# A change to a kernel

A Trainium2 kernel in raw Bass. Each change is traced through the code before it is run; then its result is given, and at the end why.

## The inputs

From the reference program:

~~~python
D_MODEL = 1024
BATCH = 1
SEQ = 256
DEPTH = 2
GRID_W = 64
N_HEADS = 16
HEAD_DIM = D_MODEL // N_HEADS
MAX_WIN_ROWS = 8
WIN_COLS = 16
COL_QBLOCK = 16
COL_BAND = COL_QBLOCK + WIN_COLS
NEG_INF = -1e30
CONV_WIDTH = 3
PEER_HEADS = 8
PEER_N_KEYS = 128
PEER_N_EXPERTS = PEER_N_KEYS * PEER_N_KEYS
PEER_TOPK = 16
PEER_KEY_DIM = 256
PEER_HALF_DIM = PEER_KEY_DIM // 2
PEER_TOK_CHUNK = 128
N_MIXERS = 2
RMS_EPS = 1e-6
HEAD_DIM_2 = 64
ROPE_THETA = 10000.0
NORM_EPS = 1e-6
Q_BLOCK = 128
NEG_INF_2 = -1e30
FORCE_SELECT = 1e9
NSA_HEADS = 8
NSA_KV_GROUPS = 2
NSA_HEADS_PER_GROUP = NSA_HEADS // NSA_KV_GROUPS
NSA_CMP_LEN = 32
NSA_CMP_STRIDE = 16
NSA_SEL_LEN = 64
NSA_SEL_TOPK = 16
NSA_WINDOW = 512
NSA_BRANCHES = 3
MOBA_HEADS = 8
MOBA_BLOCK = 256
MOBA_TOPK = 3
MEM_LEN = 256
MEM_HEADS = 4
RET_HEADS = 4
RET_QK_DIM = D_MODEL // RET_HEADS
RET_V_DIM = 2 * D_MODEL // RET_HEADS
RET_CHUNK = 128
NSA_Q_W = NSA_HEADS * HEAD_DIM_2
NSA_KV_W = NSA_KV_GROUPS * HEAD_DIM_2
def setup_inputs(seed=0):
    out = dict(first_inputs(seed))
    for name, value in second_inputs(seed + 1).items():
        if name != "x":
            out[name + "_2"] = value
    return out
def setup_inputs(seed=0):
    import zlib
    import numpy as np
    out = dict(_drawn_inputs(seed))
    spreads = {}
    factors = {'norm_ffn': 4.047,
     'l0_norm_g_2': 8.0,
     'l0_nsa_gate_b_2': 8.0,
     'l0_cmp_pe_k_2': 8.0,
     'l0_cmp_pe_v_2': 3.538,
     'l1_norm_g_2': 2.773,
     'l1_w_mem_kv_2': 3.07,
     'mem_norm_g_2': 8.0,
     'final_norm_g_2': 2.791}
    for name, (base, spread) in spreads.items():
        noise = np.random.default_rng([zlib.crc32(name.encode()), seed]).standard_normal(out[name].shape)
        drawn = base * np.exp(spread * noise) if base else spread * noise
        out[name] = jnp.asarray(drawn.astype(out[name].dtype))
    for name, factor in factors.items():
        out[name] = (out[name] * factor).astype(out[name].dtype)
    return out
~~~

## The kernel

This version passes the check below. Parts that the changes do not touch are left out, as marked.

~~~python
import math
from contextlib import ExitStack
import numpy as np
import concourse.bass as bass
from concourse import mybir
F32 = mybir.dt.float32
F32R = mybir.dt.float32r
BF16 = mybir.dt.bfloat16
U32 = mybir.dt.uint32
I32 = mybir.dt.int32
ALU = mybir.AluOpType
ACT = mybir.ActivationFunctionType
AX = mybir.AxisListType.X
P = 128
SEQ, D = 256, 1024
TT = SEQ // P
KT = D // P
CHUNK = 512
# ... lines 19 to 22 left out
NA_HEADS, HEAD = 16, 64
PEER_HEADS, N_KEYS, TOPK = 8, 128, 16
HP = 2 * PEER_HEADS
HK = PEER_HEADS * TOPK
NSA_HEADS, NSA_GROUPS = 8, 2
CMP_LEN, CMP_STRIDE = 32, 16
N_CMP = (SEQ - CMP_LEN) // CMP_STRIDE + 1
MOBA_HEADS, MEM_HEADS = 8, 4
RET_HEADS, RET_QK, RET_V = 4, 256, 512
# ... lines 32 to 47 left out
ARENA = 32768
L_QT, L_KT, L_V, L_BIAS, L_O, L_OT = 0, 2048, 4096, 6144, 14336, 16384
P_LOW = 16384
P_QT, P_SC, P_KEYS, P_TOP = P_LOW, P_LOW + 4096, P_LOW + 8192, P_LOW + 10240
# ... lines 52 to 58 left out
O_PROJ, O_ROPED, O_T = 0, 13312, 17408
O_DECAY = 22016
O_YT = O_ROPED
UNIT = 1024
# ... lines 63 to 75 stand in the diff
        self.at = {}
        self.bank, self.turn, self.own = [], [], []
        self.filled, self.told = [0] * 8, [0] * 8
        self.next = {ring: 0 for ring in self.RINGS}
    def add(self, name, count=1, own=True, ring="all"):
        for _ in range(count):
            b = self.RINGS[ring][self.next[ring] % len(self.RINGS[ring])]
            self.next[ring] += 1
            self.at.setdefault(name, []).append(len(self.bank))
# ... lines 85 to 135 left out
def build(nc, d, out):
    ctx = ExitStack()
    with ctx:
# ... lines 139 to 141 left out
        def sem(name):
            if name not in sems:
                sems[name] = ctx.enter_context(nc.semaphore(name))
            return sems[name]
        place_at = [(nc.sbuf_base + 63) // 64 * 64]
        def place(name, shape, dt=F32, at=None):
            size = math.prod(shape[1:]) * (2 if dt == BF16 else 4)
            if at is None:
                at = place_at[0]
                place_at[0] += (size + 63) // 64 * 64
            place_of[name] = at
            return nc.alloc_sbuf_tensor_at(name, list(shape), dt, offset=at)
        place_of = {}
        resid = place("resid", [P, TT, D])
        xh, xl = place("xh", [P, KT, SEQ], F32R), place("xl", [P, KT, SEQ], F32R)
# ... lines 157 to 163 stand in the diff
        iota = place("iota", [P, TOPK])
        convw = place("convw", [P, KT, 3])
        pos_i = place("pos_i", [P, TT], I32)
        gate_b = place("gate_b", [P, 24])
        pe_k = place("pe_k", [P, CMP_LEN])
        pe_v = place("pe_v", [P, CMP_LEN])
        w2k = place("w2k", [P, 2, HEAD])
        w2v = place("w2v", [P, HEAD])
        ret_stats = place("ret_stats", [P, RET_HEADS * TT, 2])
        bn = place("bn", [P, 6])
        assert place_at[0] <= nc.sbuf_usable_end, (place_at[0], nc.sbuf_usable_end)
        def parts(name, words, tiles):
            size = tiles * SEQ
            return [place(f"{name}_{p}", [P, tiles, SEQ], F32R, place_of["arena"] + 4 * (words + k * size))
                    for k, p in enumerate("hl")]
        na_out = parts("na_out", L_OT, KT)
        conv_out = parts("conv_out", C_YT, KT)
        mem_in_T = parts("mem_in", E_T, KT)
        ev_out = parts("ev_out", E_YT, EVEN_OUT // P)
# ... lines 183 to 198 stand in the diff
        def view(off, *shape):
            n = math.prod(shape)
            names = "abcd"[:len(shape)]
            v = arena[:, off:off + n]
# ... lines 203 to 206 left out
        def aux_view(off, *shape):
            n = math.prod(shape)
            names = "abcd"[:len(shape)]
            v = aux[:, off:off + n]
# ... lines 211 to 217 left out
        def weight(name, w, cols, order=None):
            first_unit[name], chunk_end[name] = len(units), []
            for c in order or range(-(-cols // CHUNK)):
                c0 = c * CHUNK
# ... lines 222 to 274 left out
        def bank(j):
            return banks[J.bank[j]]
        filled = [sem(f"bank{b}_filled") for b in range(8)]
        read = [sem(f"bank{b}_read") for b in range(8)]
        def wait_filled(eng, j):
            if j in unit_of:
                eng.wait_ge(units_used, unit_of[j])
# ... lines 282 to 289 left out
        const_loaded = sem("const_loaded")
        N_CONST = 12
        norm_loaded = sem("identity_and_gains_loaded")
        x_loaded = sem("x_loaded")
        landed = [sem(f"raw{s}_landed") for s in range(RAW)]
        hi_ready, lo_ready = sem("unit_high_ready"), sem("unit_low_ready")
        units_used = sem("units_used")
        x_whole, x_high, x_low = sem("x_whole"), sem("x_high"), sem("x_low")
        extra_loaded = {n: sem(f"{n}_loaded") for n in ("bias", "keys", "cmpw", "decay", "gain", "mem", "masks", "lanes")}
        residual_ready = sem("residual_ready")
        RES = {n: i + 1 for i, n in enumerate(("wo", "peer0", "conv", "peer1", "between", "even", "odd"))}
        dve_step, act_step = sem("dve_step"), sem("act_step")
        squared, scale_ready = sem("norm_squared"), sem("norm_scale_ready")
        exponent = sem("exponent_set")
        summed, row_scale = sem("norm_summed"), sem("norm_row_scale")
        ret_shifted = sem("ret_variance_shifted")
        ret_var, ret_scale = sem("ret_variance"), sem("ret_scale")
# ... lines 307 to 314 stand in the diff
        roped = sem("roped")
        cmp_ready, cmp_exp_in, cmp_exp = sem("cmp_ready"), sem("cmp_exp_in"), sem("cmp_exp")
        tables = sem("rope_tables")
        stored_out = sem("output_stored")
        nsa_gate = sem("nsa_gate")
        silu_done = sem("silu_done")
        ret_ready = sem("ret_scores_ready")
        conv_ready = sem("conv_ready")
        final_ready = sem("final_ready")
        gate_in = sem("gate_in")
        angle_ready = sem("angle_ready")
        def unit_wait(base, i):
            return i * 4 + base
# ... lines 328 to 346 left out
        acts = view(0, N_KEYS, SEQ)
# ... lines 348 to 354 left out
        def half(t, h, a, b):
# ... lines 356 to 416 left out
        w1 = {"k": view(E_W1K, CMP_LEN, HEAD), "v": view(E_W1V, CMP_LEN, HEAD)}
# ... lines 418 to 430 left out
        def _(sp):
            for t in range(TT):
                sp.dma_start(resid[:, t, :], d["x"][t * P:(t + 1) * P, :]).then_inc(x_loaded, 16)
            def load(n):
                src, kts, cols = units[n]
# ... lines 436 to 440 left out
            while n < len(units):
# ... lines 442 to 446 left out
                for name in ("w_upT", "w_down"):
                    with sp.Fori(0, N_KEYS // RAW) as i:
                        for k in range(RAW):
                            sp.wait_ge(lo_ready, unit_wait(n + k - RAW + 1, i))
# ... lines 451 to 459 left out
        def _(pool):
# ... lines 461 to 487 left out
            def dump(name):
                if DEBUG:
                    pool.wait_ge(residual_ready, 4 * RES[name])
                    pool.dma_start(d["dbg"][RES[name] - 1], resid[:]).then_inc(sem("dbg"), 16)
            for layer, done in enumerate(("wo", "conv")):
                row_scales()
                pool.dma_start(view(P_KEYS, HP, N_KEYS), d["keysT"][layer])\
                    .then_inc(extra_loaded["keys"], 16)
                pool.wait_ge(x_low, XG[f"norm_peer{layer}"] + 4)
                pool.dma_start(lanes[:], d["c_lanes"].partition_broadcast(P)).then_inc(extra_loaded["lanes"], 16)
                dump(done)
                if layer == 1:
                    pool.wait_ge(units_used, first_unit["down1"] + HALF)
# ... lines 501 to 507 stand in the diff
                dump(("peer0", "peer1")[layer])
            pool.dma_start(inv_freq, d["c_inv_freq"].partition_broadcast(P)).then_inc(extra_loaded["masks"], 16)
            pool.dma_start(causal, d["c_causal"]).then_inc(extra_loaded["masks"], 16)
            pool.dma_start(cmp_mask, d["c_cmp_mask"]).then_inc(extra_loaded["masks"], 16)
            row_scales()
            for kv in "kv":
                for g in range(NSA_GROUPS):
                    pool.dma_start(w1[kv][g * HEAD:(g + 1) * HEAD], d[f"w1_{kv}"])\
# ... lines 516 to 530 left out
        def _(pe):
            at = [0]
# ... lines 533 to 539 left out
            def done(ins, j):
                ins.then_inc(filled[J.bank[j]], 1)
# ... lines 542 to 556 left out
            def project(name, forms, lhs, tiles=KT, k=0, after=lambda u: None, ready=None):
                for form in forms:
                    js = [take(name, k), take(name, k + 1)]
                    k += 2
                    for k0 in range(0, tiles, UKT):
                        n = unit[0]
                        cols = units[n][2]
# ... lines 564 to 566 left out
                        for part in range(2):
                            pe.wait_ge((hi_ready, lo_ready)[part], n + 1)
                            for kk in range(UKT):
                                kt = k0 + kk
                                for xp in range(2 - part):
# ... lines 572 to 574 left out
                                    for b in range(2):
# ... lines 576 to 578 left out
                                        elif form == "T" or b == 0:
                                            for m in range(2):
                                                c0 = (2 * b + m) * P
# ... lines 582 to 590 left out
                        last.then_inc(units_used, 1)
# ... lines 592 to 624 left out
            def peer(layer):
                project(f"query{layer}", "TTTT", x_in, ready=norm_parts(f"peer{layer}"))
                qT = view(P_QT, HP, SEQ)
                keys = view(P_KEYS, HP, N_KEYS)
                pe.wait_ge(extra_loaded["keys"], 16 * (layer + 1))
                for k in range(8):
# ... lines 631 to 634 left out
                    for i in range(4):
                        last = pe.matmul(bank(j)[:, i * P:(i + 1) * P], lhsT=qT[:, 4 * q + i, t * P:(t + 1) * P],
                                         rhs=keys[:, 4 * q + i, :], start=True, stop=True)
                    done(last, j)
# ... lines 639 to 645 stand in the diff
                    if t >= 2 or not isinstance(i, int):
                        pe.wait_ge(gelu_done, unit_wait(N_KEYS * layer + t - 1, i))
                    for part in range(2):
                        pe.wait_ge((hi_ready, lo_ready)[part], unit_wait(n + 1, i))
                        for k in range(KT):
                            for xp in range(2 - part):
                                last = pe.matmul(banks[b][:, 0:SEQ], lhsT=w[part][:, k, :], rhs=x_in[xp][:, k, :],
                                                 start=(k == 0 and part == 0 and xp == 0), stop=(k == KT - 1 and part == 1))
                    last.then_inc(units_used, 1)
                def down(t, i=0, start=False, stop=False):
                    n = d0 + t
                    g = [x[:, t % SPLIT, :] for x in (gh, gl)]
                    for part in range(2):
                        pe.wait_ge((hi_ready, lo_ready)[part], unit_wait(n + 1, i))
                        w = (wh, wl)[part][:, n % SPLIT, :]
                        for gp in range(2 - part):
                            if part == 0:
                                pe.wait_ge((g_high, g_low)[gp], unit_wait(N_KEYS * layer + t + 1, i))
                            for m in range(TT):
                                for h in range(2):
                                    last = pe.matmul(banks[4 + 2 * m + h][:, :], lhsT=g[gp][:, m * P:(m + 1) * P],
# ... lines 667 to 718 stand in the diff
                            down(k, i)
                    norm("mem", view(0, TT, D))
                with pe.Fori((3 * HALF // 8) if layer else HALF // 4, N_KEYS // 4 - 1) as i:
                    for k in range(4):
                        down(k, i)
                for t in range(N_KEYS - 4, N_KEYS):
                    down(t, stop=(t == N_KEYS - 1))
                unit[0] += 2 * N_KEYS
            def even_steps(c, u):
                for kind, k in EVEN_PLAN.get((c, u), ()):
# ... lines 729 to 758 left out
                    elif kind == "cmp_S":
# ... lines 760 to 763 left out
                        for hh in range(4):
                            h = 2 * hh + k
                            for t in range(TT):
                                c0 = (hh * TT + t) * 16
# ... lines 768 to 870 left out
        def _(act):
            def step(ins):
                ins.then_inc(act_step, 1)
                act.wait_ge(act_step, count("act"))
# ... lines 875 to 879 left out
            def high(n, i=0):
                kts, cols = (1, UNIT) if units[n] is None else units[n][1:]
                act.wait_ge(landed[n % RAW], i * 16 + 16 * (n // RAW + 1))
                if n >= SPLIT:
                    act.wait_ge(units_used, unit_wait(n - SPLIT + 1, i))
                act.activation(wh[:, n % SPLIT, 0:kts * cols], raw[:, n % RAW, 0:kts * cols], ACT.Copy)\
                    .then_inc(hi_ready, 1)
# ... lines 887 to 890 left out
            def split_x(name, dst, count_=4, whole=None):
                for g in range(count_):
                    n = XG[name] + g
                    if whole is None:
                        j = J.of(name, g)
                        wait_filled(act, j)
                        act.activation(dst[0][:, 2 * g:2 * g + 2, :].rearrange("p a b -> p (a b)"), bank(j)[:, :],
                                       ACT.Copy).then_inc(x_high, 1)
                    else:
                        act.wait_ge(x_whole, whole(g)[0])
                        act.activation(whole(g)[1], whole(g)[2], ACT.Copy).then_inc(x_high, 1)
# ... lines 902 to 916 left out
            def attention(name, order, heads, base, some=None):
                for kind, a in order if some is None else [order[k] for k in some]:
                    n, family = base + a, heads[a][0]
                    if kind == "S":
                        act.wait_ge(scores_shifted, n + 1)
                        for t in range(TT):
                            row = s_buf[:, n % 3, t, 0:key_tiles(family, t) * P]
                            ins = act.activation(row, row, ACT.Exp,
# ... lines 925 to 928 left out
                        ins.then_inc(weights_ready, 1)
# ... lines 930 to 933 left out
            def peer(layer):
# ... lines 935 to 939 left out
                sc = view(P_SC, TT, HP, N_KEYS)
# ... lines 941 to 943 left out
                u0, d0 = first_unit[f"up{layer}"], first_unit[f"down{layer}"]
                assert issued[0] == u0 + SPLIT
                def gelu(t, i=0):
                    act.wait_ge(units_used, unit_wait(u0 + t + 1, i))
                    dst = acts[:, bass.ds(i * 4 + t, 1), :].rearrange("p a b -> p (a b)")
                    act.activation(dst, banks[t % 2][:, 0:SEQ], ACT.Gelu).then_inc(gelu_done, 1)
                def tiles(t0, t1):
                    with act.Fori(0, (t1 - t0) // 4) as i:
# ... lines 952 to 979 stand in the diff
                            high(d0 + k, i)
                            gated_high(k, i)
                    for t in range(t1 - (t1 - t0) % 4, t1):
# ... lines 983 to 991 stand in the diff
                    gated_tiles(MEM_SPLIT, N_KEYS)
                issued[0] = d0 + N_KEYS
                if layer == 1:
                    highs(first_unit["mem0"])
            def even_steps(c, u):
                for kind, k in EVEN_PLAN.get((c, u), ()):
# ... lines 998 to 1000 left out
                    elif kind == "hid":
# ... lines 1002 to 1099 left out
        def _(dve):
            def step(ins):
                ins.then_inc(dve_step, 1)
                dve.wait_ge(dve_step, count("dve"))
            def tell(ins, s, n):
                ins.then_inc(s, 1)
                dve.wait_ge(s, n)
            def read_out(ins, j):
                ins.then_inc(read[J.bank[j]], 1)
                wait_read(dve, j)
            tt, ts, stt = dve.tensor_tensor, dve.tensor_scalar, dve.scalar_tensor_tensor
            issued = [0]
            def low(n, i=0):
                kts, cols = (1, UNIT) if units[n] is None else units[n][1:]
                dve.wait_ge(hi_ready, unit_wait(n + 1, i))
                tt(wl[:, n % SPLIT, 0:kts * cols], raw[:, n % RAW, 0:kts * cols],
                   wh[:, n % SPLIT, 0:kts * cols].bitcast(F32), ALU.subtract).then_inc(lo_ready, 1)
# ... lines 1117 to 1184 left out
            def attention(name, order, heads, base, mask, scale, finish, some=None):
                for kind, a in order if some is None else [order[k] for k in some]:
                    n = base + a
                    if kind == "S":
# ... lines 1189 to 1193 left out
                        if heads[a][0] in CAUSAL:
                            for t in range(TT):
                                w = key_tiles(heads[a][0], t) * P
                                ins = stt(s[:, t, 0:w], bank(j)[:, t * SEQ:t * SEQ + w], scale, m[:, t, 0:w],
                                          ALU.mult, ALU.add)
                            read_out(ins, j)
                            for t in range(TT):
                                w = key_tiles(heads[a][0], t) * P
                                ins = dve.tensor_reduce(top[:, t:t + 1], s[:, t, 0:w], AX, ALU.max, negate=True)
# ... lines 1203 to 1211 left out
                    elif kind == "O":
# ... lines 1213 to 1218 left out
            def peer(layer):
                u0, d0 = first_unit[f"up{layer}"], first_unit[f"down{layer}"]
                lows(u0)
                sc = view(P_SC, TT, HP, N_KEYS)
# ... lines 1223 to 1229 stand in the diff
                at = P_TOP + TT * 3 * HK
                off = [at]
                def scratch(*shape):
                    v = view(off[0], *shape)
                    off[0] += math.prod(shape)
                    return v
                sv = scratch(HP, TOPK)
                si = scratch(HP, TOPK)
                si_f = scratch(HP, TOPK)
                rest = scratch(N_KEYS)
                cand = scratch(PEER_HEADS, CANDS)
                rest2 = scratch(CANDS)
                best = scratch(PEER_HEADS, TOPK)
                pos_u = scratch(PEER_HEADS, TOPK)
                part = scratch(5, HK)
# ... lines 1245 to 1252 stand in the diff
                    pstep(dve.match_replace(tmp, values[:, 0:8], src, LOWEST))
                    pstep(dve.max(values[:, 8:16], tmp))
                    pstep(dve.max_index(index[:, 8:16].bitcast(U32), values[:, 8:16], tmp))
                def pstep(ins, columns=HK):
                    step(ins)
                    between(columns)
                wait_read(dve, J.of(f"scores{layer}", 7))
                for t in range(TT):
# ... lines 1261 to 1277 left out
                    for i, (n, op) in enumerate(((4, ALU.logical_shift_right), (2, ALU.logical_shift_right),
                                                 (NARROW - 1, ALU.bitwise_and), (TOPK - NARROW, ALU.bitwise_and),
                                                 (0, ALU.logical_shift_right))):
                        pstep(ts(part[:, i].bitcast(U32), pu, n, None, op))
                    pstep(dve.tensor_copy(part_f, part.bitcast(U32)), 5 * HK)
                    pstep(stt(part_f[:, 0], part_f[:, 1], float(WIDE * TOPK // NARROW - WIDE), part_f[:, 0],
                              ALU.subtract, ALU.max))
                    pstep(stt(part_f[:, 3], part_f[:, 4], float(WIDE * TOPK), part_f[:, 3], ALU.is_lt, ALU.mult))
                    pstep(tt(part_f[:, 1], part_f[:, 2], part_f[:, 3], ALU.add))
                    sih = si_f.rearrange("p (h s) k -> p h s k", s=2)
                    for i in range(2):
                        a = part_f[:, i].rearrange("p (h k) -> p h k", k=TOPK).unsqueeze(3)\
                            .to_broadcast([P, PEER_HEADS, TOPK, TOPK])
                        lane = iota[:, 0:TOPK].unsqueeze(1).unsqueeze(1).to_broadcast([P, PEER_HEADS, TOPK, TOPK])
                        pstep(tt(pick, a, lane, ALU.is_equal), HK * TOPK)
                        pstep(tt(pick, pick, sih[:, :, i].unsqueeze(2).to_broadcast([P, PEER_HEADS, TOPK, TOPK]), ALU.mult),
# ... lines 1294 to 1305 stand in the diff
                    step(dve.reciprocal(red, red))
                    tell(tt(g, g, red.unsqueeze(2).to_broadcast([P, PEER_HEADS, TOPK]), ALU.mult), top_ready, 4 * layer + 2 + t + 1)
                for t in range(TT):
# ... lines 1309 to 1397 stand in the diff
                            low(d0 + k, i)
                            gated_low(k, i)
                    for t in range(t1 - (t1 - t0) % 4, t1):
# ... lines 1401 to 1409 stand in the diff
                    gated_tiles(MEM_SPLIT, N_KEYS)
                issued[0] = d0 + N_KEYS
                if layer == 1:
                    lows(first_unit["mem0"])
                dve.wait_ge(units_used, d0 + N_KEYS)
                for c in range(2):
                    for t in range(TT):
                        r = resid[:, t, c * CHUNK:(c + 1) * CHUNK]
                        updated(tt(r, banks[4 + 2 * t + c][:, :], r, ALU.add))
# ... lines 1419 to 1429 left out
            def na_finish(a, j, r):
                for t in range(TT):
                    ins = ts(na_o[:, t, a * HEAD:(a + 1) * HEAD], bank(j)[:, t * HEAD:(t + 1) * HEAD], r[:, t:t + 1],
# ... lines 1433 to 1520 left out
            def even_steps(c, u):
                for kind, k in EVEN_PLAN.get((c, u), ()):
# ... lines 1523 to 1557 left out
                    elif kind == "kvc":
# ... lines 1559 to 1561 left out
                        for i in range(4):
                            ins = dve.tensor_copy(vbd[32 * i:32 * i + 32, k, i, :], bank(j)[32 * i:32 * i + 32, 64:64 + HEAD])
# ... lines 1564 to 1566 left out
                    elif kind == "cmp_S":
# ... lines 1568 to 1572 left out
                        for t in range(TT):
                            ins = stt(cmp_s[:, t, k:8:2, 0:N_CMP], src[:, :, t, 0:N_CMP], HEAD ** -0.5,
# ... lines 1575 to 1603 left out
            def ev_finish(a, j, r):
# ... lines 1605 to 1610 left out
                for t in range(TT):
                    o = bank(j)[:, t * HEAD:(t + 1) * HEAD]
                    if name in ("nsa_s", "nsa_w"):
                        dst = nsa_o[:, t, h * HEAD:(h + 1) * HEAD]
                        ins = stt(dst, o, r[:, t:t + 1], dst, ALU.mult, ALU.add)
                    else:
                        z = EVEN["mz" if name == "moba" else "ez"] + h * HEAD
                        dst = ev_proj[:, t, z:z + HEAD]
                        ins = stt(dst, o, r[:, t:t + 1], dst, ALU.mult, ALU.mult)
# ... lines 1620 to 1631 left out
            def om_finish(a, j, r):
                if a == 0:
                    dve.wait_ge(silu_done, 4)
                for t in range(TT):
                    z = ODD["ez"] + a * HEAD
                    dst = od_proj[:, t, z:z + HEAD]
                    ins = stt(dst, bank(j)[:, t * HEAD:(t + 1) * HEAD], r[:, t:t + 1], dst, ALU.mult, ALU.mult)
                read_out(ins, j)
            def odd_steps(c, u):
                for kind, k in ODD_PLAN.get((c, u), ()):
# ... lines 1642 to 1648 left out
                    elif kind == "ret_S":
# ... lines 1650 to 1657 left out
                        ins = stt(ret_buf[:, k % 2, 2], bank(j)[:, SEQ:SEQ + P], RET_QK ** -0.5, decay[:, k, 0:P],
# ... lines 1659 to 1698 left out
def constants():
    q, k = np.arange(SEQ)[:, None], np.arange(SEQ)[None, :]
    causal = np.where(k <= q, 0.0, NEG).reshape(TT, P, SEQ).transpose(1, 0, 2)
    n = np.arange(16)[None, :]
    seen = (n * CMP_STRIDE + CMP_LEN - 1 <= q) & (n < N_CMP)
    cmp_mask = np.stack([np.where(seen, 0.0, NEG), seen * 1.0]).reshape(2, TT, P, 16).transpose(2, 0, 1, 3)
    f = np.float32
    inv = np.concatenate([f(1) / f(10000.0) ** (np.arange(0, 64, 2, dtype=f) / f(64)),
                          f(1) / f(10000.0) ** np.linspace(0, 1, RET_ROPE, dtype=f)])
    log_g = np.log(f(1) - f(2) ** (f(-5) - np.arange(RET_HEADS, dtype=f))).astype(f)
    dist = (k[0][None, :] - np.arange(P)[:, None]).astype(f)
    decay = np.where(dist[:, None] >= 0, np.exp(np.maximum(dist, 0)[:, None] * log_g[None, :, None]), 0)
# ... lines 1711 to 1717 stand in the diff
    from concourse.bass_utils import run_bass_kernel_spmd as _run
    i = {name: np.asarray(a) for name, a in inputs.items()}
    gains = np.stack([i["norm_mix"][0], i["norm_ffn"][0], i["norm_mix"][1], i["norm_ffn"][1],
                      i["mem_norm_g_2"], i["l0_norm_g_2"], i["l1_norm_g_2"]])
    arrays = {
        "x": i["x"][0], "mem": i["mem_2"][0],
        "positions": i["positions_2"].reshape(TT, P).T,
        "gains": gains.reshape(len(NORMS), KT, P).transpose(2, 0, 1),
# ... lines 1726 to 1729 left out
        "conv_w": i["conv_w_conv"][0].reshape(3, KT, P).transpose(2, 1, 0),
        "peer_w_query": i["peer_w_query"],
        "keysT": i["peer_sub_keys"].reshape(2, HP, N_KEYS, P).transpose(0, 3, 1, 2),
        "w_upT": i["peer_w_up"].reshape(2 * N_KEYS, N_KEYS, KT, P).transpose(0, 3, 2, 1).reshape(2 * N_KEYS, P, KT * N_KEYS),
        "w_down": i["peer_w_down"].reshape(2 * N_KEYS, N_KEYS, D),
        "l0_w_in_2": i["l0_w_in_2"], "l0_w_out_2": i["l0_w_out_2"], "l0_w_mem_kv_2": i["l0_w_mem_kv_2"],
        "l1_w_in_2": i["l1_w_in_2"], "l1_w_out_2": i["l1_w_out_2"], "l1_w_mem_kv_2": i["l1_w_mem_kv_2"],
        "gate_b": i["l0_nsa_gate_b_2"],
        "pe_k": np.concatenate([i["l0_cmp_pe_k_2"].T] * 2), "pe_v": np.concatenate([i["l0_cmp_pe_v_2"].T] * 2),
        "w1_k": i["l0_cmp_w1_k_2"].transpose(1, 0, 2), "w1_v": i["l0_cmp_w1_v_2"].transpose(1, 0, 2),
# ... lines 1740 to 1746 stand in the diff
        fed[f"in_{name}"] = a
        d[name] = nc.dram_tensor(f"in_{name}", a.shape, mybir.dt.from_np(a.dtype), kind="ExternalInput").ap()
    out = nc.dram_tensor("out_rows", (SEQ, D), F32, kind="ExternalOutput").ap()
    if DEBUG:
        d["dbg"] = nc.dram_tensor("dbg", (7, P, TT, D), F32, kind="ExternalOutput").ap()
    build(nc, d, out)
    r = _run(nc, [fed], core_ids=[0])
    return r.results[0]["out_rows"].reshape(1, SEQ, D)
~~~

## The check

Each version is built for the chip and then run in the instruction-level simulator with its race detector on. The run must end, and the outputs must be finite and agree with the reference within bounds. A version can fail by a data race, a semaphore race, a deadlock, NaN or inf, wrong values, a read of memory that it has not written, or a refusal by the build. The simulator fills memory that was never written with NaN and refuses most reads of bytes that still belong to an earlier tile. The race detector takes semaphore waits and drains, with what follows from them, as order. Queue order serves between TensorE's matmuls and transposes, except in the row-tile case below; on another engine it does not order a compute instruction's write after an earlier compute instruction's read, whatever the distance. It also counts as data races, when nothing orders them, two engines on one PSUM bank and 32-partition quadrant, reads included; two matmuls from different row tiles of one tiling mode into one bank and quadrant; and two Pool instructions in which different Q7 cores both read or both write the same 16 partitions, the cores being counted from each operand's start partition. A wait on an engine's compute instruction covers its earlier compute instructions. Most reads of SBUF or PSUM bytes last written under another tensor's name are refused, padding included.

## Change 1, to the kernel above

~~~diff
--- before.py
+++ after.py
@@ -63,13 +63,21 @@
 UKT = 2
 RAW, SPLIT = 4, 2
 HALF = N_KEYS // 2
-GROUP = 8
+QUAD = 4
+QUADS = SEQ // QUAD
+RING = 4
+FIRST, SLOTS = 72, 54
 WIDE, NARROW = 4, 4
 CANDS = WIDE * TOPK + (TOPK - WIDE) * NARROW
 MEM_SQUARES, MEM_SPLIT = HALF + 16, HALF + 34
 STEP_COLUMNS, LOW_EVERY = 110, 1050
-LEAD = 8
 DEBUG = False
+def quads_in(k):
+    return [q for q in range(QUADS) if q * SLOTS // QUADS == k]
+def tiles_before(q):
+    return FIRST + q * SLOTS // QUADS + 1
+def quads_before(t):
+    return sum(tiles_before(q) <= t for q in range(QUADS))
 class Jobs:
     RINGS = {"all": range(8), "projection": range(4), "other": range(4, 8)}
     def __init__(self):
@@ -157,7 +165,7 @@
         raw = place("raw", [P, RAW, UNIT])
         wh, wl = place("wh", [P, SPLIT, UNIT], F32R), place("wl", [P, SPLIT, UNIT], F32R)
         arena = place("arena", [P, ARENA])
-        aux = place("aux", [P, 5248])
+        aux = place("aux", [P, 6976])
         ident = place("ident", [P, P])
         gains = place("gains", [P, len(NORMS), KT])
         small = place("small", [P, 64])
@@ -183,16 +191,16 @@
         od_out = parts("od_out", O_YT, ODD_OUT // P)
         x_in = [xh, xl]
         at = place_of["aux"]
-        lanes = place("lanes", [P, N_KEYS, GROUP], BF16, at)
-        at += 2 * N_KEYS * GROUP
-        choice = place("choice", [P, 5, SEQ], BF16, at)
-        at += 2 * 5 * SEQ
-        second = place("second", [P, 2, N_KEYS, GROUP], BF16, at)
-        at += 2 * 2 * N_KEYS * GROUP
-        first_eq = place("first_eq", [P, 2, HALF, GROUP], BF16, at)
-        at += 2 * 2 * HALF * GROUP
-        first = place("first", [P, 2, 3, HALF, GROUP], BF16, at)
-        at += 2 * 2 * 3 * HALF * GROUP
+        lanes = place("lanes", [P, N_KEYS], BF16, at)
+        at += 2 * N_KEYS
+        choice = place("choice", [P, 5, SEQ], F32, at)
+        at += 4 * 5 * SEQ
+        second = place("second", [P, RING, QUAD, N_KEYS], BF16, at)
+        at += 2 * RING * QUAD * N_KEYS
+        first = place("first", [P, RING, QUAD, 3, N_KEYS], BF16, at)
+        at += 2 * RING * QUAD * 3 * N_KEYS
+        late = place("late", [P, 2, SEQ], F32, at)
+        at += 4 * 2 * SEQ
         gh, gl = (place(n, [P, SPLIT, SEQ], F32R, at + k * 4 * SPLIT * SEQ) for k, n in enumerate(("gh", "gl")))
         assert at + 8 * SPLIT * SEQ <= place_of["ident"]
         banks = [ctx.enter_context(nc.psum_tensor(f"bank{b}", [P, 512], F32)) for b in range(8)]
@@ -307,8 +315,9 @@
         scores_shifted, weights_ready = sem("scores_shifted"), sem("weights_ready")
         top_ready, top_exp = sem("top_ready"), sem("top_exp")
         top_split = sem("choices_split")
-        eq_ready, onehots = sem("first_keys_compared"), sem("onehots_ready")
+        onehots = sem("onehots_ready")
         products, weighted = sem("router_products"), sem("experts_weighted")
+        held, late_weighted = sem("router_weights_held"), sem("late_experts_weighted")
         gelu_done = sem("gelu_done")
         g_high, g_low = sem("gated_high"), sem("gated_low")
         y_ready = sem("gated_y_ready")
@@ -501,7 +510,7 @@
                     for t in range(TT):
                         pool.dma_start(view(0, TT, D)[:, t, :], d["mem"][t * P:(t + 1) * P, :])\
                             .then_inc(extra_loaded["mem"], 16)
-                    pool.wait_ge(weighted, 128 * (layer + 1))
+                    pool.wait_ge(weighted, QUADS * (layer + 1))
                     pool.dma_start(gain_bc, d["norm_final"].partition_broadcast(P)).then_inc(extra_loaded["gain"], 16)
                     row_scales()
                 row_scales()
@@ -639,7 +648,7 @@
                 u0, d0 = first_unit[f"up{layer}"], first_unit[f"down{layer}"]
                 for j in range(at[0] - 8, at[0]):
                     wait_read(pe, j)
-                g0, q0 = 64 * layer, 128 * layer
+                q0 = QUADS * layer
                 def up(t, i=0):
                     n, b = u0 + t, t % 2
                     w = [x[:, n % SPLIT, :].rearrange("p (k e) -> p k e", k=KT) for x in (wh, wl)]
@@ -667,52 +676,45 @@
                                                      rhs=w[:, h * 512:(h + 1) * 512],
                                                      start=start and part == 0 and gp == 0, stop=stop and part == 1)
                     last.then_inc(units_used, 1)
-                def router(half, q, i=0):
-                    s, c0 = q // 2 % 2, q % 2 * 4
-                    pe.wait_ge(onehots, i * 2 + (g0 + 32 * half + q // 2 + 1))
-                    if half or q >= 2 or not isinstance(i, int):
-                        pe.wait_ge(weighted, unit_wait(q0 + 64 * half + q - 1, i))
-                    for c in range(4):
+                def router(q):
+                    pe.wait_ge(onehots, q0 + q + 1)
+                    if q >= 2:
+                        pe.wait_ge(weighted, q0 + q - 1)
+                        pe.wait_ge(held, q0 + q - 1)
+                    for c in range(QUAD):
                         for p in range(3):
-                            last = pe.matmul(banks[2 + q % 2][:, c * HALF:(c + 1) * HALF],
-                                             lhsT=second[:, s, :, c0 + c], rhs=first[:, s, p, :, c0 + c],
+                            last = pe.matmul(banks[2 + q % 2][:, c * N_KEYS:(c + 1) * N_KEYS],
+                                             lhsT=second[:, q % RING, c, :], rhs=first[:, q % RING, c, p, :],
                                              start=(p == 0), stop=(p == 2))
                     last.then_inc(products, 1)
                 for t in range(2):
                     up(t)
-                with pe.Fori(0, (HALF - 4) // 4) as i:
+                with pe.Fori(0, (FIRST - 12) // 4) as i:
                     for t in range(2, 6):
                         up(t, i)
-                for t in range(HALF - 2, HALF + LEAD - 2):
+                for t in range(FIRST - 10, FIRST - 2):
                     up(t)
                 for t in range(TT):
                     j = take(f"idxT{layer}", t)
                     if t == 0:
-                        pe.wait_ge(gelu_done, N_KEYS * layer + HALF + LEAD - 2)
+                        pe.wait_ge(gelu_done, N_KEYS * layer + FIRST - 2)
                     pe.wait_ge(top_ready, 4 * layer + 2 + t + 1)
                     for i in range(3):
                         last = pe.transpose(bank(j)[:, i * P:(i + 1) * P], top_out(t, i), ident[:])
                     done(last, j)
                 for t in range(TT):
                     wait_read(pe, J.of(f"idxT{layer}", t))
-                for t in range(HALF + LEAD - 2, HALF + LEAD):
+                for t in range(FIRST - 2, FIRST):
                     up(t)
-                for k in range(4):
-                    up(HALF + LEAD + k)
-                    router(0, k)
-                with pe.Fori(1, (HALF - LEAD) // 4) as i:
-                    for k in range(4):
-                        up(HALF + LEAD + k, i)
-                        router(0, k, i)
-                for q in range(HALF - LEAD, HALF):
-                    router(0, q)
+                for k in range(N_KEYS - FIRST):
+                    up(FIRST + k)
+                    for q in quads_in(k):
+                        router(q)
                 for k in range(4):
                     down(k, start=(k == 0))
-                    router(1, k)
                 with pe.Fori(1, HALF // 4) as i:
                     for k in range(4):
                         down(k, i)
-                        router(1, k, i)
                 if layer == 1:
                     with pe.Fori(HALF // 4, 3 * HALF // 8) as i:
                         for k in range(4):
@@ -952,28 +954,44 @@
                         for k in range(4):
                             gelu(t0 + k, i)
                             high(u0 + t0 + k + SPLIT, i)
-                tiles(0, HALF + LEAD - 4)
+                tiles(0, FIRST - 4)
                 for t in range(TT):
                     act.wait_ge(top_ready, 4 * layer + t + 1)
                     g = top_out(t, 2)
                     act.activation(g, g, ACT.Exp).then_inc(top_exp, 1)
-                tiles(HALF + LEAD - 4, N_KEYS)
+                tiles(FIRST - 4, FIRST)
+                q0, late0 = QUADS * layer, (N_KEYS - FIRST - 1) * layer
+                def late_gelu(t):
+                    n = QUAD * quads_before(t)
+                    act.wait_ge(units_used, u0 + t + 1)
+                    if t >= FIRST + 3:
+                        act.wait_ge(late_weighted, late0 + t - FIRST - 2)
+                    if n:
+                        ins = act.activation(late[:, t % 2, 0:n], banks[t % 2][:, 0:n], ACT.Gelu)
+                    if n < SEQ:
+                        ins = act.activation(acts[:, t, n:SEQ], banks[t % 2][:, n:SEQ], ACT.Gelu)
+                    ins.then_inc(gelu_done, 1)
+                def hold(q):
+                    n = tiles_before(q)
+                    act.wait_ge(products, q0 + q + 1)
+                    act.activation(acts[:, n:N_KEYS, q * QUAD:(q + 1) * QUAD],
+                                   banks[2 + q % 2].rearrange("p (c i) -> p i c", c=QUAD)[:, n:N_KEYS, :], ACT.Copy)\
+                        .then_inc(held, 1)
                 def gated_high(t, i=0):
                     if t >= SPLIT or not isinstance(i, int):
                         act.wait_ge(units_used, unit_wait(d0 + t - SPLIT + 1, i))
                     src = acts[:, bass.ds(i * 4 + t, 1), :].rearrange("p a b -> p (a b)")
                     act.activation(gh[:, t % SPLIT, :], src, ACT.Copy).then_inc(g_high, 1)
-                act.wait_ge(weighted, 128 * layer + 64)
-                for t in range(SPLIT):
-                    gated_high(t)
-                with act.Fori(0, HALF // 4 - 1) as i:
-                    for k in range(2, 6):
-                        high(d0 + k, i)
-                        gated_high(k, i)
-                for t in range(HALF - 2, HALF):
-                    high(d0 + t)
-                    gated_high(t)
-                act.wait_ge(weighted, 128 * layer + 128)
+                for k in range(N_KEYS - FIRST):
+                    late_gelu(FIRST + k)
+                    if FIRST + k == N_KEYS - 2:
+                        act.wait_ge(weighted, q0 + QUADS)
+                        gated_high(0)
+                    high(u0 + FIRST + k + SPLIT)
+                    for q in quads_in(k):
+                        hold(q)
+                gated_high(1)
+                act.wait_ge(late_weighted, late0 + N_KEYS - FIRST - 1)
                 def gated_tiles(t0, t1):
                     with act.Fori(0, (t1 - t0) // 4) as i:
                         for k in range(t0, t0 + 4):
@@ -983,9 +1001,9 @@
                         high(d0 + t)
                         gated_high(t)
                 if layer == 0:
-                    gated_tiles(HALF, N_KEYS)
+                    gated_tiles(SPLIT, N_KEYS)
                 else:
-                    gated_tiles(HALF, MEM_SQUARES)
+                    gated_tiles(SPLIT, MEM_SQUARES)
                     norm(view(0, TT, D), lambda p: act.wait_ge(extra_loaded["mem"], 16 * TT))
                     gated_tiles(MEM_SQUARES, MEM_SPLIT)
                     norm_split("mem", mem_in_T)
@@ -1223,7 +1241,7 @@
                 done, tile = [0], [SPLIT]
                 def between(columns):
                     done[0] += columns + STEP_COLUMNS
-                    if done[0] >= LOW_EVERY and tile[0] < HALF + LEAD - 4:
+                    if done[0] >= LOW_EVERY and tile[0] < FIRST - 4:
                         low(u0 + tile[0])
                         tile[0] += 1
                         done[0] = 0
@@ -1245,8 +1263,8 @@
                 part_f = scratch(5, HK)
                 pick = view(P_KEYS, PEER_HEADS, TOPK, TOPK)
                 red = scratch(PEER_HEADS)
-                small_w = scratch(1, P)
-                assert off[0] <= ARENA
+                assert off[0] + P // 2 <= ARENA
+                rounded = place(f"rounded{layer}", [P, P], BF16, place_of["arena"] + 4 * off[0])
                 def top16(values, index, src, tmp):
                     pstep(dve.max(values[:, 0:8], src))
                     pstep(dve.max_index(index[:, 0:8].bitcast(U32), values[:, 0:8], src))
@@ -1294,12 +1312,12 @@
                               HK * TOPK)
                         pstep(dve.tensor_reduce(top_out(t, i).rearrange("p (h k) -> p h k", k=TOPK), pick, AX, ALU.add),
                               HK * TOPK)
-                while tile[0] < HALF + LEAD - 4:
+                while tile[0] < FIRST - 4:
                     low(u0 + tile[0])
                     tile[0] += 1
                 for t in range(TT):
                     n = TT * layer + t
-                    low(u0 + HALF + LEAD - 4 + t)
+                    low(u0 + FIRST - 4 + t)
                     g = top_out(t, 2).rearrange("p (h k) -> p h k", k=TOPK)
                     dve.wait_ge(top_exp, n + 1)
                     step(dve.tensor_reduce(red, g, AX, ALU.add))
@@ -1309,89 +1327,59 @@
                     j = J.of(f"idxT{layer}", t)
                     wait_filled(dve, j)
                     cols = slice(t * P, (t + 1) * P)
-                    w_rest = small_w[:, 0, :]
-                    step(dve.tensor_copy(choice[:, 0:2, cols], bank(j)[:, 0:2 * P].rearrange("p (a b) -> p a b", a=2)))
-                    step(dve.tensor_copy(choice[:, 2, cols], bank(j)[:, 2 * P:3 * P]))
-                    read_out(tt(w_rest, bank(j)[:, 2 * P:3 * P], choice[:, 2, cols], ALU.subtract), j)
-                    step(dve.tensor_copy(choice[:, 3, cols], w_rest))
-                    step(tt(choice[:, 4, cols], w_rest, choice[:, 3, cols], ALU.subtract))
+                    w, w1, w2 = (choice[:, k, cols] for k in (2, 3, 4))
+                    step(dve.tensor_copy(choice[:, 0:3, cols], bank(j)[:, 0:3 * P].rearrange("p (a b) -> p a b", a=3)))
+                    step(dve.tensor_copy(rounded[:], w))
+                    step(tt(w1, w, rounded[:], ALU.subtract))
+                    step(dve.tensor_copy(rounded[:], w1))
+                    read_out(tt(w2, w1, rounded[:], ALU.subtract), j)
                 dve.wait_ge(extra_loaded["lanes"], 16 * (layer + 1))
-                g0, q0 = 64 * layer, 128 * layer
-                def over(k, rows, c0):
-                    return choice[:, k, c0].unsqueeze(1).to_broadcast([P, rows, GROUP])
-                def build_keys(half, g, i=0):
-                    s, c0 = g % 2, bass.ds(i * (2 * GROUP) + g * GROUP, GROUP)
-                    number = g0 + 32 * half + g
-                    if half or g >= 2 or not isinstance(i, int):
-                        dve.wait_ge(products, i * 4 + (q0 + 64 * half + 2 * g - 2))
-                    tt(first_eq[:, s], lanes[:, half * HALF:(half + 1) * HALF, :], over(0, HALF, c0), ALU.is_equal)\
-                        .then_inc(eq_ready, 1)
-                    tt(second[:, s], lanes[:], over(1, N_KEYS, c0), ALU.is_equal)
-                def build_weights(half, g, i=0):
-                    s, c0 = g % 2, bass.ds(i * (2 * GROUP) + g * GROUP, GROUP)
-                    dve.wait_ge(eq_ready, i * 2 + (g0 + 32 * half + g + 1))
-                    for p in range(3):
-                        last = tt(first[:, s, p], first_eq[:, s], over(2 + p, HALF, c0), ALU.mult)
+                q0 = QUADS * layer
+                def build(q):
+                    s = q % RING
+                    if q >= RING:
+                        dve.wait_ge(products, q0 + q - RING + 1)
+                    for c in range(QUAD):
+                        c0 = q * QUAD + c
+                        ts(second[:, s, c, :], lanes[:], choice[:, 1, c0:c0 + 1], None, ALU.is_equal)
+                        for p in range(3):
+                            last = ts(first[:, s, c, p, :], lanes[:], choice[:, 0, c0:c0 + 1],
+                                      choice[:, 2 + p, c0:c0 + 1], ALU.is_equal, ALU.mult)
                     last.then_inc(onehots, 1)
-                def weigh(half, q, i=0):
-                    dve.wait_ge(products, unit_wait(q0 + 64 * half + q + 1, i))
-                    a = acts[:, half * HALF:(half + 1) * HALF, bass.ds(i * 16 + q * 4, 4)]
-                    tt(a, banks[2 + q % 2][:, 0:4 * HALF].rearrange("p (c i) -> p i c", c=4), a, ALU.mult)\
+                def weigh(q):
+                    n = tiles_before(q)
+                    dve.wait_ge(products, q0 + q + 1)
+                    dve.wait_ge(gelu_done, N_KEYS * layer + n)
+                    a = acts[:, 0:n, q * QUAD:(q + 1) * QUAD]
+                    tt(a, banks[2 + q % 2].rearrange("p (c i) -> p i c", c=QUAD)[:, 0:n, :], a, ALU.mult)\
                         .then_inc(weighted, 1)
+                def late_weigh(t):
+                    n = QUAD * quads_before(t)
+                    dve.wait_ge(gelu_done, N_KEYS * layer + t + 1)
+                    dve.wait_ge(held, q0 + quads_before(t))
+                    a = acts[:, t, 0:n]
+                    tt(a, late[:, t % 2, 0:n], a, ALU.mult).then_inc(late_weighted, 1)
                 def gated_low(t, i=0):
                     dve.wait_ge(g_high, unit_wait(N_KEYS * layer + t + 1, i))
                     src = acts[:, bass.ds(i * 4 + t, 1), :].rearrange("p a b -> p (a b)")
                     tt(gl[:, t % SPLIT, :], src, gh[:, t % SPLIT, :].bitcast(F32), ALU.subtract).then_inc(g_low, 1)
-                dve.wait_ge(gelu_done, N_KEYS * layer + HALF)
-                low(u0 + HALF + LEAD - 2)
-                build_keys(0, 0)
-                low(u0 + HALF + LEAD - 1)
-                build_weights(0, 0)
-                low(u0 + HALF + LEAD)
-                build_keys(0, 1)
-                build_weights(0, 1)
-                def weigh_and_build(half, k, i, ahead):
-                    ahead(k, i)
-                    weigh(half, k, i)
-                    if k % 2:
-                        build_keys(half, 2 + k // 2, i)
-                    elif k:
-                        build_weights(half, 2, i)
-                    elif not isinstance(i, int) or i:
-                        build_weights(half, 1, i)
-                def low_up(k, i):
-                    low(u0 + HALF + LEAD + 1 + k, i)
-                def low_down(k, i):
-                    low(d0 + 1 + k, i)
-                    gated_low(1 + k, i)
-                for k in range(4):
-                    weigh_and_build(0, k, 0, low_up)
-                with dve.Fori(1, (HALF - LEAD) // 4) as i:
-                    for k in range(4):
-                        weigh_and_build(0, k, i, low_up)
-                for i in range((HALF - LEAD) // 4, HALF // 4 - 1):
-                    for k in range(4):
-                        weigh_and_build(0, k, i, lambda k, i: None)
-                build_weights(0, HALF // 2 - 1)
-                for q in range(HALF - 4, HALF):
-                    weigh(0, q)
-                dve.wait_ge(gelu_done, N_KEYS * (layer + 1))
+                low(u0 + FIRST - 2)
+                build(0)
+                low(u0 + FIRST - 1)
+                for q in quads_in(0)[1:]:
+                    build(q)
+                low(u0 + FIRST)
+                for k in range(N_KEYS - FIRST):
+                    for q in quads_in(k + 1):
+                        build(q)
+                    low(u0 + FIRST + k + 1)
+                    if k:
+                        for q in quads_in(k - 1):
+                            weigh(q)
+                        if k > 1:
+                            late_weigh(FIRST + k - 1)
                 gated_low(0)
-                build_keys(1, 0)
-                low_down(0, 0)
-                build_weights(1, 0)
-                build_keys(1, 1)
-                build_weights(1, 1)
-                for k in range(4):
-                    weigh_and_build(1, k, 0, lambda k, i: low_down(k + 1, i))
-                with dve.Fori(1, HALF // 4 - 1) as i:
-                    for k in range(4):
-                        weigh_and_build(1, k, i, lambda k, i: low_down(k + 1, i))
-                build_weights(1, HALF // 2 - 1)
-                for k in range(HALF - 4, HALF):
-                    if k < HALF - 2:
-                        low_down(k + 1, 0)
-                    weigh(1, k)
+                late_weigh(N_KEYS - 1)
                 def gated_tiles(t0, t1):
                     with dve.Fori(0, (t1 - t0) // 4) as i:
                         for k in range(t0, t0 + 4):
@@ -1401,9 +1389,9 @@
                         low(d0 + t)
                         gated_low(t)
                 if layer == 0:
-                    gated_tiles(HALF, N_KEYS)
+                    gated_tiles(1, N_KEYS)
                 else:
-                    gated_tiles(HALF, MEM_SQUARES)
+                    gated_tiles(1, MEM_SQUARES)
                     norm_scale("mem")
                     gated_tiles(MEM_SQUARES, MEM_SPLIT)
                     norm_parts("mem", dst=mem_in_T)
@@ -1711,7 +1699,7 @@
     c = {"c_ident": np.eye(P), "c_iota": np.arange(TOPK), "c_causal": causal, "c_cmp_mask": cmp_mask,
          "c_inv_freq": inv, "c_decay": decay}
     c = {name: np.ascontiguousarray(a, dtype=f) for name, a in c.items()}
-    c["c_lanes"] = np.repeat(np.arange(N_KEYS), GROUP).reshape(N_KEYS, GROUP).astype(mybir.dt.np(BF16))
+    c["c_lanes"] = np.arange(N_KEYS).astype(mybir.dt.np(BF16))
     return c
 def kernel(**inputs):
     import concourse.bacc as _bacc
@@ -1740,7 +1728,7 @@
         "w2_k": i["l0_cmp_w2_k_2"], "w2_v": i["l0_cmp_w2_v_2"],
         **constants(),
     }
-    nc = _bacc.Bacc("TRN2", target_bir_lowering=False, num_devices=1)
+    nc = _bacc.Bacc("TRN2", target_bir_lowering=False, num_devices=1, dynamic_dma_scratch_size=8192)
     d, fed = {}, {}
     for name, a in arrays.items():
         a = np.ascontiguousarray(a)
~~~

### Trace

1. Hunks in order.
- Constants: `GROUP`, `LEAD` go; `QUAD=4, QUADS=64, RING=4, FIRST=72, SLOTS=54` and three helpers come.
- `aux` grows from 5248 to 6976 words; `lanes`, `choice` (now F32), `second`, `first` are reshaped, `first_eq` goes, `late` comes.
- Semaphores: `eq_ready` goes; `held`, `late_weighted` come. The Pool wait becomes `weighted >= 64*(layer+1)`.
- TensorE: `router(q)` covers all 128 first keys, four columns per bank, banks 2 and 3, interleaved with `up`.
- ScalarE: `late_gelu`, `hold`, and a new gated order.
- VectorE: `rounded` replaces `small_w`; `build`, `weigh(q)`, `late_weigh`.
- Host: `c_lanes` has 128 values; DMA scratch is set to 8192.

2. Space. Bytes in aux: 256 + 5120 + 4096 + 12288 + 2048 + 4096 = 27904 = 4*6976, so the assert on `ident` holds with equality. Growth is 6912 bytes per partition. The Trainium skill gives 16 KiB as the usual descriptor scratch; halving it frees 8192, more than the growth. `rounded`: `off` starts at 16384+10240+768 = 27392; scratch adds 256*3+128+896+112+128+128+640+640+8 = 3448, giving 30840, and 30840+64 is below 32768. Space closes.

3. Split of the weights. `choice[:,2]` holds w. `rounded` is written as bf16(w), then w1 = w - rounded, then `rounded` is rewritten after a `step` wait, then w2. Every read of `rounded` follows a write under that name. `first` is bf16, so its three planes are bf16(w), bf16(w1), bf16(w2). In `ts(..., choice[:, 0, c0:c0+1], choice[:, 2+p, c0:c0+1], is_equal, mult)` both pointer scalars are fp32; the skill asks only that the two share a dtype. Lanes 0..127 are exact in bf16. Legal, with values kept.

4. Partition of the tiles. `tiles_before(q)` = 73 + 54q//64. Slot k = 54q//64 runs from 0 (q=0) to 53 (q=63). For q=0, n=73: `weigh` takes tiles 0..72 and `hold` tiles 73..127. `quads_before(72)`=0, `quads_before(73)` counts slots up to 0, which is q=0 and q=1 (54//64=0), so late columns are 0..7. At t=126 and t=127 the count is 64, so n=256 and only `late` is written. Each (tile, column) is multiplied once. Late tiles number 55 (73..127), matching `late0`.

5. `late` reuse: t=75 waits `late_weighted >= 1`, which is `late_weigh(73)`, the earlier user of slot 1. t=127 waits 53, `late_weigh(125)`. Good. Ring reuse: `build(4)` waits `products >= 1`, router 0. Good.

6. Could the arena scratch still be in use when `hold` writes tiles 73..127? `top_out` lies in tiles 104..106 and `rounded` in tile 120. `hold(0)` waits `products`, router 0 waited `onehots`, and VectorE's `build(0)` follows its choice steps. The chain covers those reads.

7. TensorE writes to banks 2 and 3: `router(q)` for q>=2 waits `weighted >= q0+q-1` and `held >= q0+q-1`, so both readers of quad q-2 are done. The four column groups are opened and closed one after another, so a `start` clearing the bank's bits hurts no open group.

8. Are the two readers of one bank ordered against each other? ScalarE: `act.wait_ge(products, q0 + q + 1)`, then reads `banks[2 + q % 2]` at `n:N_KEYS`. VectorE: `dve.wait_ge(products, q0 + q + 1)`, `dve.wait_ge(gelu_done, N_KEYS * layer + n)`, then reads the same bank at `0:n`. Take layer 0, q=0: n=73. ScalarE trip k=0 runs `late_gelu(72)` (gelu_done 73), `high(u0+74)`, then `hold(0)`. VectorE trip k=1 runs `build` of slot 2, `low(u0+74)`, then `weigh(0)`. `gelu_done >= 73` is met before `hold(0)`. `low(u0+74)` waits `hi_ready` of `high(u0+74)`, which ScalarE also issues before `hold(0)`.

9. Other waits VectorE makes before `weigh(0)`. `build` of slot 2 has q=3 (162//64=2), with no products wait. `late_weigh`, which holds the only `held` wait on VectorE, first runs in trip k=2, after `weigh(0)`. In the other direction, ScalarE before `hold(0)` waits nothing on `weighted`. So `hold(0)` and `weigh(0)` are unordered.

10. Middle trip, q=32: slot 27, n=100. ScalarE trip 27: `late_gelu(99)`, `high(u0+101)`, then `hold(32)`. VectorE trip 28: `build` of slot 29 is q=35 (34 gives 28, 36 gives 30), waiting `products >= 32`, router 31, hence `held` only through quad 29. `low(u0+101)` again stops at the `high` before `hold(32)`. `weigh(32)` needs router 32, hence `held` through quad 30. Last, q=63: slot 53, n=126; `late_gelu(125)` and `high(u0+127)` precede `hold(63)`, and VectorE trip 54 needs only `low(u0+127)`. The pair is open on every quad.

11. Does it matter that both are reads of disjoint columns? The skill's PSUM page says a ScalarE read and a VectorE read of one bank and quadrant raise `PSUM_COLLISION`, disjoint columns included. Both operands span 128 partitions, so all quadrants meet; the check counts reads. In the old code only VectorE read the router's products in these banks.

12. Deadlock: router(2), slot 1, waits `weighted >= 1` from VectorE trip 1 and `held >= 1` from ScalarE trip 0; both need only earlier TensorE work. At t=126 ScalarE waits all 64 `weighted`; `weigh(63)` needs `gelu_done` 126 and `low(u0+127)`, both produced earlier. `late_gelu(127)` waits 53, reached in VectorE trip 54. No cycle appears.

13. Weighing. Space, values, slot reuse and progress close. The shared bank read by `hold(q)` and `weigh(q)` lacks an order on any schedule, first at q=0 of layer 0. The forecast is a data race as a PSUM bank conflict between ScalarE and VectorE on bank 2.

Verdict before the run: it fails with a data race (chance of passing: 5 in 100).

### Result

The version failed with a data race.

~~~text
PsumBankConflict: PSUM bank conflict (core 0): DVE READ(bank2) and the earlier Activation READ(bank2) both use PSUM bank 2, partitions 0-31, and nothing orders them: the earlier instruction is Activation instruction #291 and engine DVE is only synchronized with Activation instructions through #290.
Prior Instruction I-13726 : ACT Activation wait:S[router_products]>=1 out=[dt.float32@arena_55_set+18688:[[32768, 128], [256, 55], [1, 4]]] in=[dt.float32@bank2_set+73:[[512, 128], [1, 55], [128, 4]], 0, 1, 0] func=ActivationFunctionType.Copy  update:S[router_weights_held]++1
Current Instruction I-17628 : DVE TensorTensor wait:S[gelu_done]>=73 out=[dt.float32@arena_55_set:[[32768, 128], [256, 73], [1, 4]]] in=[dt.float32@bank2_set:[[512, 128], [1, 73], [128, 4]], dt.float32@arena_55_set:[[32768, 128], [256, 73], [1, 4]]] op=AluOpType.mult  update:S[experts_weighted]++1
~~~

## Trying a fix

Step 9 found it: the earlier read is ScalarE's `hold(0)`, writing from word 18688, tile 73 of `acts`; the current one is VectorE's `weigh(0)` over 73 tiles at `gelu_done >= 73`. Instruction #291 lacks a wait. `weigh(q)` must wait for `held` of its own quad.

~~~diff
--- before.py
+++ after.py
@@ -1351,4 +1351,5 @@
                     dve.wait_ge(products, q0 + q + 1)
                     dve.wait_ge(gelu_done, N_KEYS * layer + n)
+                    dve.wait_ge(held, q0 + q + 1)
                     a = acts[:, 0:n, q * QUAD:(q + 1) * QUAD]
                     tt(a, banks[2 + q % 2].rearrange("p (c i) -> p i c", c=QUAD)[:, 0:n, :], a, ALU.mult)\
~~~

Each `weigh(q)` now follows `hold(q)`, and `hold(q+2)` already follows `weigh(q)` through `router(q+2)`. `hold(q)` runs in ScalarE trip k and needs VectorE only up to trip k, while `weigh(q)` comes in trip k+1, so no cycle forms, also where a slot has two quads. `held` gains one per quad, 64 per layer, matching `q0`. The remaining risks are the halved DMA scratch and left-out users of `aux`; passing is likely. Chance of passing: 84 in 100.

The patched version passed the check.

The pass confirms that the added wait on `held` orders the two readers and brings no deadlock; the patched version was not run on a chip. It cures the fault. It gives up the overlap of `hold(q)` with `weigh(q)`, and makes the `products` wait in `weigh` redundant. No other printed place needs mending. "Instruction #291 lacks a wait" is false: #291 is ScalarE's read, which waits on `router_products`; VectorE's read lacked the wait, being "only synchronized with Activation instructions through #290".

## Why change 1 failed

The rule comes from the check and the Trainium skill's PSUM page: two engines on one bank and 32-partition quadrant conflict, reads included, even at disjoint columns. Before the change only VectorE read the router's products in banks 2 and 3, so no second reader of them had to be ordered.

A chip would be exposed too: the page measured ScalarE-read against VectorE-read on one bank and quadrant raising `PSUM_COLLISION`, mostly with wrong data, when the reads overlap in time. This kernel on a chip: not run.

The trace in hindsight. The forecast before the run was right. Steps 8 and 9 decided it, and both hold: everything that `weigh(0)` waited for was met before `hold(0)`, and the first `held` wait on VectorE is in `late_weigh(73)`, trip k=2. Recounting the slots, the reuse of `late`, the 27904 bytes and the waits at q=32 and q=63 gives the trace's numbers. Step 6 places `top_out` in tiles 104 to 106, though its definition is left out, and step 2 takes the 16 KiB default scratch from a skill page. The patched version's pass settles, for the check, the doubts on space, operand legality, value splitting, slot reuse and progress in steps 2, 3, 5 and 12.

To carry over. When a change gives a second engine a read of a PSUM bank and 32-partition quadrant, check that the two readers are ordered against each other as well as each against the matmul; a shared wait on the producer does not order the readers against each other, and disjoint columns of one bank and quadrant do not help.
